# A change to a kernel

A Trainium2 kernel in raw Bass. Each change is traced through the code before it is run; then its result is given, and at the end why.

## The inputs

From the reference program:

~~~python
D_MODEL = 1024
BATCH = 1
SEQ = 256
DEPTH = 1
N_MEM = 256
EPS = 1e-6
MLSTM_HEADS = 4
MLSTM_HEAD_DIM = D_MODEL // MLSTM_HEADS
MLSTM_DIM = MLSTM_HEADS * MLSTM_HEAD_DIM
MLSTM_CHUNK = 128
CONV_WIDTH = 4
SGU_GROUPS = 8
SGU_GROUP_DIM = D_MODEL // SGU_GROUPS
SGU_DIM = SGU_GROUPS * SGU_GROUP_DIM
SGU_CHUNK = 128
N_BRANCH = 2
IN_WIDTHS = (2 * MLSTM_DIM, MLSTM_DIM, MLSTM_DIM, MLSTM_HEADS, MLSTM_HEADS, SGU_DIM, SGU_DIM, N_BRANCH * D_MODEL)
IN_DIM = sum(IN_WIDTHS)
SPLIT_POINTS = tuple(int(s) for s in np.cumsum(IN_WIDTHS)[:-1])
XATTN_HEADS = 4
XATTN_HEAD_DIM = D_MODEL // XATTN_HEADS
XATTN_DIM = XATTN_HEADS * XATTN_HEAD_DIM
MOE_GROUPS = 4
EXPERTS_PER_GROUP = 8
N_EXPERTS = MOE_GROUPS * EXPERTS_PER_GROUP
MOE_TOPK = 2
EXPERT_FF = D_MODEL // 2
MOE_BLOCK = 128
GRID_W = 64
CTX_LEN = 256
D_HYENA = 512
HYENA_ORDER = 2
FILTER_EMB = 33
FILTER_WIDTH = 64
FILTER_TARGET = 1e-2
FAST_DECAY_PCT = 0.3
SLOW_DECAY_PCT = 1.5
N_HEADS = 4
HEAD_DIM = 64
def setup_inputs(seed=0):
    out = dict(first_inputs(seed))
    for name, value in second_inputs(seed + 1).items():
        if name != "x":
            out[name + "_2"] = value
    return out
def setup_inputs(seed=0):
    import zlib
    import numpy as np
    out = dict(_drawn_inputs(seed))
    spreads = {}
    factors = {'norm_mix_g': 3.42,
     'b_gate': 8.0,
     'conv_b': 48.899,
     'mh_norm_g': 4.691,
     'sgu_norm_g': 5.064,
     'b_s': 4.104,
     'norm_x_g': 7.07,
     'norm_mem_g': 8.0,
     'b_rg': 64.0,
     'b_re': 37.744,
     'norm_f_g': 8.532,
     'b_ada_2': 3.325,
     'g_mix_post_2': 34.407,
     'g_ffn_pre_2': 2.725,
     'g_ffn_post_2': 36.074,
     'hy_conv_b_2': 28.69,
     'hy_f_b1_2': 18.183,
     'hy_f_b2_2': 19.125,
     'hy_f_b3_2': 4.639,
     'hy_f_freq_2': 25.343,
     'lambda_q1_2': 3.177,
     'lambda_k1_2': 170.824,
     'att_subln_g_2': 39.624,
     'norm_moe_g': 8.0,
     'w_rg': 3.051,
     'w_re': 3.004,
     'w1': 2.82,
     'g_mix_pre_2': 2.772,
     'hy_f_w1_2': 3.161,
     'hy_f_w2_2': 2.89,
     'hy_f_w3_2': 3.025,
     'lambda_q2_2': 8.0,
     'lambda_k2_2': 64.0}
    for name, (base, spread) in spreads.items():
        noise = np.random.default_rng([zlib.crc32(name.encode()), seed]).standard_normal(out[name].shape)
        drawn = base * np.exp(spread * noise) if base else spread * noise
        out[name] = __import__('jax').numpy.asarray(drawn.astype(out[name].dtype))
    for name, factor in factors.items():
        out[name] = (out[name] * factor).astype(out[name].dtype)
    return out
~~~

## The kernel

This version passes the check below. Parts that the changes do not touch are left out, as marked.

~~~python
from collections import deque
from contextlib import ExitStack
import concourse.bass as bass
from concourse import mybir
ALU = mybir.AluOpType
ACT = mybir.ActivationFunctionType
AX_X = mybir.AxisListType.X
F32 = mybir.dt.float32
F32R = mybir.dt.float32r
I32 = mybir.dt.int32
P = 128
D = 1024
KD = D // P
N = 256
NT = N // P
EPS = 1e-6
H = 4
# ... lines 18 to 25 left out
DHY = 512
# ... lines 27 to 82 left out
    before = len(units)
# ... lines 84 to 103 left out
def two_blocks(nc, w, out):
# ... lines 105 to 120 left out
    with ExitStack() as ctx:
# ... lines 122 to 131 left out
        arena, arena_parts = both("arena", [P, 16384])
# ... lines 133 to 135 left out
        ident = sb("ident", [P, P])
        ones = sb("ones", [P, P])
        before = sb("before", [P, P])
# ... lines 139 to 162 left out
        PS = [ctx.enter_context(nc.psum_tensor(f"bank{b}", [P, 512], F32)) for b in range(8)]
# ... lines 164 to 212 left out
        Kall = tiles(4096, 4, DHY)
# ... lines 214 to 216 left out
        kT4 = tiles(4096, H, 512)
# ... lines 218 to 291 left out
        for name in ("E_ready G_ready O_rms On_ready SVn_ready Y_ready Z_ready a_ready choice_ready "
                     "comb2_ready comb_ready consts count_ready if_zeros gmoe_in ctx_in decay_cols dexp dmax down filt_arg "
                     "filt_in squared hid_ones fw3_in filt_sin gate_rows hF_ready h_rms if_ready lam_dot lam_exp lam_in mem_in "
                     "misc_in norm_hat norm_rms out_stored p_ready qk_ready order_ready pick_ready G2_ready O_ms O_clamped rope_done rope_in "
# ... lines 296 to 346 left out
            def did(ins, on=None, hold=True):
                which, value = on if isinstance(on, tuple) else (chain if on is None else on, None)
                ins.then_inc(which, 1)
                if value is None:
                    value = count[id(which)] = count.get(id(which), 0) + 1
                if hold:
                    eng.wait_ge(which, value)
# ... lines 354 to 358 left out
        def full(eng, name):
            b, n = JOB[name]
            eng.wait_ge(bank_full[b], n + 1)
            return PS[b]
# ... lines 363 to 368 left out
        def free(name):
            return bank_free[JOB[name][0]], JOB[name][1] + 1
        @block.tensor
        def _(pe):
# ... lines 373 to 375 left out
            def take(name, bank=None):
                b = jobs[0] % 8 if bank is None else bank
                if bank is None:
# ... lines 379 to 385 left out
            def give(name, mm):
                mm.then_inc(bank_full[JOB[name][0]], 1)
                given.append(JOB[name])
# ... lines 389 to 470 left out
            def turn_block(name, src, t, g):
                ps = take(name)
                for j in range(4):
                    mm = pe.transpose(ps[:, j * P:(j + 1) * P], src[:, t, (4 * g + j) * P:(4 * g + j + 1) * P], ident[:])
                give(name, mm)
            def turn(names, src, hats=None, tiles_of=range(NT)):
                for t in tiles_of:
# ... lines 478 to 481 left out
            def stay_busy(n, ps=PS[7]):
                for _ in range(n):
                    pe.transpose(ps[:, 0:P], ident[:], ident[:])
            pe.wait_ge(s["consts"], 9)
            stay_busy(10)
            turn([f"mixT{i}" for i in range(4)], hat0, hats=0, tiles_of=(0,))
            pe.wait_ge(s["sheet1_in"], 16 * len(SHEET1))
            ps = take("sheet1")
            give("sheet1", pe.transpose(ps[:, 0:S1_ROWS], sheet[0:S1_ROWS, :], ident[0:S1_ROWS, 0:S1_ROWS]))
            turn([f"mixT{i}" for i in range(4)], hat0, hats=0, tiles_of=(1,))
# ... lines 492 to 503 left out
            def ada_sum(j):
# ... lines 505 to 509 left out
                else:
                    for c in range(4):
                        mm = pe.transpose(ps[:, c * P:(c + 1) * P], parts[:, c * P:(c + 1) * P], ident[:])
# ... lines 513 to 535 left out
            give("sheet2", pe.transpose(ps[:, 0:S2_ROWS], sheet[0:S2_ROWS, :], ident[0:S2_ROWS, 0:S2_ROWS]))
            pe.wait_ge(s["gate_rows"], 3)
            ps = take("ifcols")
            for i, src in enumerate((rows[0:H, 3, 0:N], rows[0:H, 3, N:2 * N])):
                for t in range(NT):
                    mm = pe.transpose(ps[:, (2 * i + t) * H:(2 * i + t + 1) * H], src[:, t * P:(t + 1) * P], ident[0:H, 0:H])
            give("ifcols", mm)
            def scores(h):
                ps = take(f"mrow{h}")
                give(f"mrow{h}", pe.matmul(ps[:, 0:N], ident[0:H, h:h + 1].broadcast_to([H, P]), rows[0:H, 3, 2 * N:3 * N],
# ... lines 546 to 586 left out
            for i in range(2):
                ps = take(f"ws{i}")
                for j in range(4):
                    mm = pe.transpose(ps[:, j * P:(j + 1) * P], ws[:, 4 * i + j, :], ident[:])
# ... lines 591 to 639 left out
            turn(xT, hat2, hats=4, tiles_of=(0,))
# ... lines 641 to 643 left out
            turn(xT, hat2, hats=4, tiles_of=(1,))
# ... lines 645 to 665 left out
            def weights_turned(h):
                pe.wait_ge(s["p_ready"], 2 * (h + 1))
                ps = take(f"xpT{h}")
                for m in range(NT):
                    for t in range(NT):
                        mm = pe.transpose(ps[:, m * N + t * P:m * N + (t + 1) * P], pXs[h % 2][:, t, m * P:(m + 1) * P], ident[:])
# ... lines 672 to 704 left out
            def raw_turn(t):
                emptied(pe, f"xout0_{t}", f"xout1_{t}")
                for g in range(2):
                    name = f"moeT{2 * t + g}"
                    ps = take(name)
                    for j in range(4):
                        mm = pe.transpose(ps[:, j * P:(j + 1) * P], x_columns[t][:, 4 * g + j, :], ident[:])
# ... lines 712 to 716 left out
            def spectrum(n, bank=None):
# ... lines 718 to 721 left out
                ps = take(f"spec{o}{part}{f}", bank)
# ... lines 723 to 764 left out
            def slots_turned(n):
                reach(pe, moe["gate"], n + 1)
                reach(pe, moe["xg"], 2 * n + 2)
                for t in range(NT):
                    mm = pe.transpose(PS[1][:, t * P:(t + 1) * P], gateB[:, t, :], ident[:])
# ... lines 770 to 783 left out
            def turned(n, j):
                reach(pe, moe["h13"], 2 * n + j + 1)
                reach(pe, moe["hid"], 2 * n + j)
                for k in range(KF):
                    mm = pe.transpose(PS[3][:, k * P:(k + 1) * P], h13[:, j, k * P:(k + 1) * P], ident[:])
# ... lines 789 to 872 left out
            for job, _ in p4c:
                take(job)
            for q in range(2):
                quarter_high("p4x", q)
                for job, places in p4c:
                    three_terms(PS[JOB[job][0]], places, q, ctx_parts, weights("p4x", q, KD), KD, HIGH_WEIGHTS)
            for q in range(2):
                quarter_low("p4x", q)
                for job, places in p4c:
                    mm = three_terms(PS[JOB[job][0]], places, q, ctx_parts, weights("p4x", q, KD), KD, LOW_WEIGHTS)
                quarter_read("p4x", q, mm)
            for q in range(2, 4):
                split_quarter("p4x", q, ctx_parts, p4c)
            def token_turn(q):
                if q == 0:
                    turn([f"hT{i}" for i in range(4)], hatH, hats=8)
            split_product("p5x", ctx_parts, token_jobs("p5c"), between=token_turn)
            for place in ROW_PLACES:
                high_places.append(place)
                last_in[place] = None
            def half_of_features(q):
                if q in (0, 2):
                    pe.wait_ge(act_low, 30 + q)
            for j in range(3):
                split_product(f"p{j}", hT_parts, [(f"hy{j}_{c}", [(i * N, N, None, (2 * c + i) * P) for i in range(2)]) for c in range(2)],
                              between=half_of_features if j == 0 else None)
            split_tokens("p4", "p4", hT_parts)
            emptied(pe, *jobs_of("hy", 3, 2))
            for t in range(NT):
                for i in range(3):
                    ps = take(f"utok{t}{i}")
                    for j in range(4):
                        mm = pe.transpose(ps[:, j * P:(j + 1) * P], uT[:, 4 * i + j, t:N:2], ident[:])
                    give(f"utok{t}{i}", mm)
            def filler(name, *qs):
                tag = {"p3": "p3", "p5": "p5", "p6": "gg0", "p7": "gg1", "p8": "gg2", "p9": "gg3"}[name]
                for q in qs:
                    split_quarter(name, q, hT_parts, token_jobs(tag), banks=(6, 7))
            def bank(name):
                while jobs[0] % 8 in (6, 7):
                    jobs[0] += 1
                return take(name)
            def transformed(o):
                tabs = unit("dftB", 2, N, 0), unit("dftB", 2, N, 512)
                for parity in range(2):
                    if o:
                        pe.wait_ge(s["Z_ready"], parity + 1)
                    else:
                        emptied(pe, f"utok{parity}0")
                    for part in range(2):
                        ps = bank(f"U{o}{part}{parity}")
                        give(f"U{o}{part}{parity}", pe.matmul(ps[:], tabs[part][:, parity, 0:P], (Z if o else UT)[:, parity, 0:DHY],
                                                              start=True, stop=True))
            def convolved(o):
                tabs = unit("dftB", 1, N, 1024), unit("dftB", 1, N, 1536)
                for parity in range(2):
                    pe.wait_ge(s["Y_ready"], 2 * o + parity + 1)
                    ps = bank(f"conv{o}{parity}")
                    for part, Y in enumerate((Yre, Yother)):
                        mm = pe.matmul(ps[:], tabs[part][:, 0, parity:N:2], Y[:, parity, :], start=(part == 0), stop=(part == 1))
                    give(f"conv{o}{parity}", mm)
                if o:
                    used("dftB")
            transformed(0)
            filler("p3", 0, 1, 2, 3)
            convolved(0)
            transformed(1)
            filler("p5", 0, 1, 2, 3)
            filler("p6", 0)
            convolved(1)
            filler("p6", 1)
            pe.wait_ge(s["Z_ready"], 4)
            for t in range(NT):
                ps = bank(f"zT{t}")
                for j in range(4):
                    mm = pe.transpose(ps[:, j * P:(j + 1) * P], Z[:, t, j * P:(j + 1) * P], ident[:])
                give(f"zT{t}", mm)
            pe.wait_ge(s["rope_done"], 2)
            for t in range(NT):
                ps = bank(f"qT{t}")
# ... lines 953 to 967 stand in the diff
                for i in range(2):
                    ps = take(f"ds{n}{i}", 2 * (n % 2) + i)
                    give(f"ds{n}{i}", pe.matmul(ps[:], qT4[64 * i:64 * i + 64, h, t * P:(t + 1) * P], kT4[64 * i:64 * i + 64, h, :],
                                                start=True, stop=True))
            def turned_weights(n):
                pe.wait_ge(s["a_ready"], n + 1)
                ps = take(f"aT{n}", 4)
                for j in range(4):
                    mm = pe.transpose(ps[:, j * P:(j + 1) * P], P12[:, n % 2, 0, j * P:(j + 1) * P], ident[:])
                give(f"aT{n}", mm)
            def attended(n):
                emptied(pe, f"aT{n}")
                ps = take(f"do{n}", 5)
                for j in range(4):
# ... lines 982 to 987 stand in the diff
                filler(("p7", "p8", "p9")[(n + 1) // 4], (n + 1) % 4)
                turned_weights(n)
                if n:
                    attended(n - 1)
            filler("p9", 1)
            attended(H * NT - 1)
            filler("p9", 2, 3)
            UNIT_END[SLOT["hT"]] = PART_END[-1]
            for place in ROW_PLACES:
                high_places.remove(place)
            for q in range(4):
                place = 4 * hT_place + q
                high_places.append(place)
                last_in[place] = "hT"
            def wide_jobs(tag):
                return [(f"{tag}{half}_{t}", [(0, 512, t, 512 * half)]) for t in range(NT) for half in range(2)]
            emptied(pe, "zT0", "zT1")
            pe.wait_ge(act_low, 34)
            def heads_turned(q):
                if q == 3:
                    pe.wait_ge(s["On_ready"], 8)
                    for t in range(NT):
                        ps = take(f"oT{t}")
                        for j in range(4):
                            mm = pe.transpose(ps[:, j * P:(j + 1) * P], O[:, t, j * P:(j + 1) * P], ident[:])
                        give(f"oT{t}", mm)
            while jobs[0] % 8:
                jobs[0] += 1
            split_product("hyup", zT_parts, wide_jobs("hyo"), 4, between=heads_turned)
            pe.wait_ge(act_low, 36)
            wide = wide_jobs("atto")
            for job, _ in wide[0:2]:
                take(job)
            for q in range(4):
                quarter_ready("attup", q)
                for job, places in wide[0:2]:
                    mm = three_terms(PS[JOB[job][0]], places, q, oT_parts, weights("attup", q, 4), 4)
                    if q == 3:
                        give(job, mm)
            for job, places in wide[2:4]:
                take(job)
                for q in range(4):
                    mm = three_terms(PS[JOB[job][0]], places, q, oT_parts, weights("attup", q, 4), 4)
                    if job == wide[3][0]:
                        if q == 3:
                            give(job, mm)
                        quarter_read("attup", q, mm, q == 3)
                    if job == wide[3][0] and q == 1:
                        pe.wait_ge(s["comb2_ready"], 2)
                        turn([f"c2T{i}" for i in range(4)], comb2, tiles_of=(0,))
                if job == wide[2][0]:
                    give(job, mm)
            def mixed_out(t, j, q, terms):
                return three_terms(PS[JOB[f"mo{j}_{t}"][0]], [(0, 512, t, 0)], q, comb2T_parts, weights(f"mo{j}", q, KD), KD, terms)
            for j in range(2):
                take(f"mo{j}_0")
                for q in range(4):
                    quarter_high(f"mo{j}", q)
                    if j == 0 and q in (0, 2):
                        pe.wait_ge(act_low, 37 + q // 2)
                    mixed_out(0, j, q, HIGH_WEIGHTS)
            pe.wait_ge(s["comb2_ready"], 4)
            turn([f"c2T{i}" for i in range(4)], comb2, tiles_of=(1,))
            def low_terms(j):
                for q in range(4):
                    quarter_low(f"mo{j}", q)
                    mm = mixed_out(0, j, q, LOW_WEIGHTS)
                give(f"mo{j}_0", mm)
            def second_tile(j, *qs):
                for q in qs:
                    mm = mixed_out(1, j, q, TERMS)
                    if q == 3:
                        give(f"mo{j}_1", mm)
                    quarter_read(f"mo{j}", q, mm, q == 3)
            low_terms(0)
            pe.wait_ge(act_low, 40)
            take("mo0_1")
            second_tile(0, 0, 1)
            low_terms(1)
            second_tile(0, 2, 3)
            take("mo1_1")
            second_tile(1, 0, 1)
            turn([f"fT{i}" for i in range(4)], hat1, hats=10, tiles_of=(0,))
# ... lines 1071 to 1073 left out
            for j in range(EARLY):
                take(f"gut{j}_0")
                for q in range(4):
# ... lines 1077 to 1080 left out
                    if j == EARLY - 1 and q == 2:
                        turn([f"fT{i}" for i in range(4)], hat1, hats=10, tiles_of=(1,))
# ... lines 1083 to 1095 left out
            def hidden_turned(j):
                emptied(pe, f"gut{j}_0", f"gut{j}_1")
                ps = take(f"guT{j}")
                for c in range(2):
                    for t in range(NT):
                        mm = pe.transpose(ps[:, c * N + t * P:c * N + (t + 1) * P], hidden_tok[:, 2 * j + t, c * P:(c + 1) * P], ident[:])
# ... lines 1102 to 1138 left out
        def _(dve):
# ... lines 1140 to 1170 left out
            def hat(dst, src, tiles_of=range(NT), by_place=False):
                for t in tiles_of:
# ... lines 1173 to 1193 left out
            did(dve.tensor_reduce(pick[:], ident[:].rearrange("p (g r) -> p r g", g=4)[:, 0:2 * H, :], AX_X, ALU.add), s["pick_ready"])
# ... lines 1195 to 1855 left out
        def _(act):
            did = chained(act, act_chain)
            norms, highs = [0], [0]
            def split_high(count=4):
                for _ in range(count):
                    n = highs[0]
                    highs[0] += 1
                    if n < len(SPLIT):
# ... lines 1864 to 1874 left out
                        act.activation(high, src, ACT.Copy).then_inc(high_ready, 1)
            def split_activations(names, parts, plain=actT, which=range(4)):
                for i in which:
                    emptied(act, names[i])
                    act.activation(eighth(i, parts[0]), eighth(i, plain), ACT.Copy).then_inc(act_high, 1)
            def split_banks(names, parts, places, k=4):
                for name, place in zip(names, places):
                    ps = full(act, name)
                    act.activation(parts[0][place], ps[:].rearrange("p (k n) -> p k n", k=k), ACT.Copy).then_inc(act_high, 1)
            def rms(src, dst, tiles_of=range(NT)):
                for t in tiles_of:
# ... lines 1886 to 1934 left out
            did(act.activation(if_parts, ps[:, 0:N], ACT.Copy), free("iftok"))
# ... lines 1936 to 1948 left out
            for j in range(2):
                if j:
                    split_high()
                for t in range(NT):
                    nm = f"v{j}_{t}"
                    ps = full(act, nm)
                    did(act.activation(V(t, j)[:, :, 0:DH], ps[:].rearrange("p (h n) -> p h n", h=2), ACT.Copy), free(nm))
# ... lines 1956 to 2003 left out
            def ada(j):
# ... lines 2005 to 2007 left out
                did(act.activation(ada_parts(j), ps[:], ACT.Copy), free(f"adaA{j}"), hold=False)
# ... lines 2009 to 2017 left out
            def values(j, tiles_of=range(NT)):
                for t in tiles_of:
                    nm = f"xv{j}_{t}"
                    ps = full(act, nm)
                    did(act.activation(V2[:, t, j * 512:(j + 1) * 512], ps[:], ACT.Copy), free(nm))
# ... lines 2023 to 2049 left out
            for i in range(4):
                nm = f"xq{i // 2}_{i % 2}"
                ps = full(act, nm)
                did(act.activation(qT2[:, 2 * i:2 * i + 2, :], ps[:].rearrange("p (k n) -> p k n", k=2), ACT.Copy), free(nm))
# ... lines 2054 to 2080 left out
            def raw_turned(i):
                t, g = divmod(i, 2)
                ps = full(act, f"moeT{i}")
                did(act.activation(actT[:, 4 * g:4 * g + 4, t * P:(t + 1) * P], ps[:].rearrange("p (k n) -> p k n", k=4), ACT.Copy),
                    free(f"moeT{i}"), hold=False)
            def rms_of_x(t):
# ... lines 2087 to 2097 left out
                did(act.activation(hat3[:, t, :].rearrange("p (k q) -> p k q", k=KD), x[:, t, :].rearrange("p (q k) -> p k q", k=KD),
                                   ACT.Copy, scale=msq[:, n, 1:2]), s["moe_hat"], hold=False)
# ... lines 2100 to 2106 left out
            def spectrum(o, part):
                full(act, f"spec{o}{part}1")
                for f in range(2):
                    nm = f"spec{o}{part}{f}"
                    ps = full(act, nm)
                    did(act.activation(spectra[:, f, o, part, :], ps[:], ACT.Copy), free(nm), hold=False)
# ... lines 2113 to 2121 left out
            def gt(n):
# ... lines 2123 to 2125 left out
                act.activation(gate_rest, PS[1][:, 0:N], ACT.Copy, accum_out=slot_gate).then_inc(moe["gt"], 1)
            def h(n, j):
                reach(act, moe["upped"], 2 * n + j + 1)
                reach(act, moe["turned"], 2 * n)
                act.activation(h13[:, j, :].rearrange("p (k q) -> p k q", k=KF),
                               PS[2][:].rearrange("p (q k) -> p k q", k=KF), ACT.Copy).then_inc(moe["h13"], 1)
# ... lines 2132 to 2134 left out
                act.activation(silT[:, j], PS[3][:].rearrange("p (k a c) -> p k a c", k=KF, a=2)[:, :, 0, :], ACT.Silu)\
                   .then_inc(moe["sil"], 1)
            def high(n, half):
                reach(act, moe["down"], 2 * n + half + 1)
                reach(act, moe["gt"], n + 1)
                reach(act, moe["scattered"], 4 * n)
                act.activation(yB[0][:, half * 512:(half + 1) * 512], PS[4 + half][:], ACT.Copy, scale=slot_gate)\
                   .then_inc(moe[f"y{half}"], 1)
            def step(n, col, after, before):
                h(n, 0)
                if not after and before:
                    spectrum(1, 1)
                sil(n, 0)
                gt(n)
                if after and not before:
                    split_activations([f"ctxT{i}" for i in range(4)], ctx_parts, hcT)
                h(n, 1)
                sil(n, 1)
                high(n, 0)
                high(n, 1)
            def alone(n, col):
                step(n, col, False, False)
            def settle(passes):
                act.wait_ge(moe["gt"], PAIRS * passes)
                if passes > 1:
                    act.wait_ge(moe["acc"], 4 * PAIRS * passes)
            pass_program(act, settle, step, alone)
            split_high(3)
            act.wait_ge(moe["acc"], 4 * PAIRS)
            rms(x, tiles(2048, NT, D), (0,))
            split_high(1)
            rms(x, tiles(2048, NT, D), (1,))
            for t in range(NT):
                act.wait_ge(s["x_new"], t + 1)
                rms(x, hatH, (t,))
            split_high(4)
            hT = [f"hT{i}" for i in range(4)]
            for n in (1, 3):
                t, g = divmod(n, 2)
                ps = full(act, hT[n])
                for j in range(4):
                    k = 4 * g + j
                    did(act.activation(hT_plain[:, k, t * P:(t + 1) * P], ps[:, j * P:(j + 1) * P], ACT.Identity,
                                       scale=gsc[:, 0, k:k + 1], bias=adaT[:, k, 0:1]), free(hT[n]) if j == 3 else None, hold=False)
            split_activations(hT, hT_parts, hT_plain, (0, 2, 1, 3))
            def evicted(tag, dst, first=0):
                for t in range(NT):
                    name = f"{tag}_{t}"
                    ps = full(act, name)
                    did(act.activation(dst[:, first + t, :], ps[:], ACT.Copy), free(name), hold=False)
            evicted("p4c", Kall, NT)
            split_high(4)
            evicted("p5c", Vall, NT)
            split_high(4 * 4)
            evicted("p4", Kall)
            def even_halves(o):
                for part in range(2):
                    ps = full(act, f"U{o}{part}0")
                    did(act.activation(evens[:, part, :], ps[:], ACT.Copy), free(f"U{o}{part}0"), hold=False)
            for t in range(NT):
                for i in (1, 2):
                    ps = full(act, f"utok{t}{i}")
                    did(act.activation(UT[:, t, i * 512:(i + 1) * 512], ps[:], ACT.Copy), free(f"utok{t}{i}"), hold=False)
            even_halves(0)
            split_high(4)
            evicted("p3", Q)
            split_high(2)
            even_halves(1)
            split_high(2)
            evicted("p5", Vall)
            def tile_places(k):
                return [(slice(None), slice(0, 4), slice(t * P, (t + 1) * P)) for t in range(NT)]
            split_banks(["zT0", "zT1"], zT_parts, [(slice(None), slice(0, 4), slice(t, N, 2)) for t in range(NT)])
            def gate_columns(j):
                act.wait_ge(s["Y_ready"], 4)
                for t in range(NT):
                    nm = f"gg{j}_{t}"
                    ps = full(act, nm)
                    did(act.activation(G2[:, t, j * 512:(j + 1) * 512], ps[:], ACT.Copy), free(nm), hold=False)
            full(act, "qT1")
# ... lines 2215 to 2226 stand in the diff
                act.wait_ge(s["dmax"], n + 1)
                if n >= 2:
                    full(act, f"aT{n - 2}")
                for i in range(2):
                    nm = f"ds{n}{i}"
                    ps = full(act, nm)
                    did(act.activation(P12[:, n % 2, i, :], ps[:], ACT.Exp, scale=0.125, bias=stat[:, o + 2 + i:o + 3 + i],
                                       accum_out=stat[:, o + 4 + i:o + 5 + i]), s["dexp"])
# ... lines 2235 to 2245 stand in the diff
                did(act.activation(aT[:, n % 2], ps[:].rearrange("p (k n) -> p k n", k=4), ACT.Copy), free(f"aT{n}"), hold=False)
            split_high(1)
            act.wait_ge(s["O_clamped"], 1)
            for n in range(H * NT):
                h, t = divmod(n, NT)
                o = Oc[:, t, h * DV:(h + 1) * DV]
                did(act.activation(o, o, ACT.Square, scale=OSCALE, accum_out=stat[:, 32 + n:33 + n]), s["O_rms"] if n == 7 else None)
            split_high(2)
            act.wait_ge(s["O_ms"], 1)
            did(act.activation(stat[:, 32:40], stat[:, 32:40], ACT.Sqrt), s["O_rms"])
            gate_columns(3)
            split_high(3)
            def gates(t):
                for half in range(2):
                    emptied(act, f"gg{2 * half}_{t}", f"gg{2 * half + 1}_{t}")
                    g = G2[:, t, half * D:(half + 1) * D]
                    did(act.activation(g, g, ACT.Sigmoid), s["G2_ready"], hold=False)
            gates(0)
            split_banks(["oT0", "oT1"], oT_parts, tile_places(4))
            split_high(2)
            gates(1)
            did(act.activation(stat[:, 58:59], eps[:, 0:1], ACT.Sqrt))
            split_high()
            def eighths(t):
                return [(slice(None), slice(4 * g, 4 * g + 4), slice(t * P, (t + 1) * P)) for g in range(2)]
            split_banks(["c2T0", "c2T1"], comb2T_parts, eighths(0))
            split_high()
            split_banks(["c2T2", "c2T3"], comb2T_parts, eighths(1))
            fT = [f"fT{i}" for i in range(4)]
            def modulated(names, dst, n):
                t, g = divmod(n, 2)
                ps = full(act, names[n])
                for j in range(4):
                    k = 4 * g + j
                    did(act.activation(dst[:, k, t * P:(t + 1) * P], ps[:, j * P:(j + 1) * P], ACT.Identity,
                                       scale=gsc[:, 2, k:k + 1], bias=adaT[:, 16 + k, 0:1]), free(names[n]) if j == 3 else None, hold=False)
            rms_of_banks("mo", 0, hat1)
            split_high(1)
            act.wait_ge(s["x_new"], 4)
            rms(x, hat1, (0,))
            split_high(2)
            modulated(fT, ff_plain, 1)
            split_activations(fT, ff_parts, ff_plain, (0, 1))
            split_high(1)
            rms_of_banks("mo", 1, hat1)
            split_high(2)
            act.wait_ge(s["x_new"], 6)
            rms(x, hat1, (1,))
            split_high(2)
            modulated(fT, ff_plain, 3)
            split_activations(fT, ff_parts, ff_plain, (2, 3))
            def first_silu(j, t):
                ps = full(act, f"gut{j}_{t}")
                did(act.activation(ffs[:, t, 256 * j:256 * (j + 1)], ps[:, 0:256], ACT.Silu), s["gut_silu"], hold=False)
            for j in range(EARLY):
                for t in range(NT):
                    first_silu(j, t)
                split_high()
            def hidden_highs(j):
                emptied(act, f"up{j}")
                for f in (2 * j, 2 * j + 1):
                    act.activation(ff_high(f), ffT[:, f, :], ACT.Copy).then_inc(hidden_high, 1)
            def early_highs(j):
                ps = full(act, f"guT{j}")
                for c in range(2):
                    act.activation(ff_high(2 * j + c), ps[:, c * N:(c + 1) * N], ACT.Copy).then_inc(early_high, 1)
            for j in range(EARLY, FC // 2):
                split_high()
                ps = full(act, f"gate{j}")
                if j < 2 * EARLY:
                    emptied(act, *[f"gut{i}_{j - EARLY}" for i in range(EARLY)])
                else:
                    emptied(act, f"up{j - 2}")
                did(act.activation(ffs[:, j % 2, :], ps[:], ACT.Silu), free(f"gate{j}"))
                if j > EARLY:
                    hidden_highs(j - 1)
                if EARLY < j <= 2 * EARLY:
                    early_highs(j - EARLY - 1)
            split_high()
            hidden_highs(FC // 2 - 1)
# ... lines 2326 to 2329 left out
        def _(pool):
# ... lines 2331 to 2333 left out
            did(pool.memset(ident[:], 0.0))
# ... lines 2335 to 2337 left out
            pool.affine_select(out=ident[:], in_=ident[:], compare_op=ALU.not_equal, fill=1.0, base=0, pattern=[[-1, P]],
# ... lines 2339 to 2419 left out
            def rotate(v, tiles_of=range(NT)):
                for t in tiles_of:
# ... lines 2422 to 2430 left out
                    did(pool.tensor_tensor(a, a, b, ALU.add), s["rope_done"])
# ... lines 2432 to 2436 left out
            rotate(Kall)
# ... lines 2438 to 2547 left out
~~~

## The check

Each version is built for the chip and then run in the instruction-level simulator with its race detector on. The run must end, and the outputs must be finite and agree with the reference within bounds. A version can fail by a data race, a semaphore race, a deadlock, NaN or inf, wrong values, a read of memory that it has not written, or a refusal by the build. The simulator fills memory that was never written with NaN and refuses most reads of bytes that still belong to an earlier tile. The race detector takes semaphore waits and drains, with what follows from them, as order. Queue order serves between TensorE's matmuls and transposes, except in the row-tile case below; on another engine it does not order a compute instruction's write after an earlier compute instruction's read, whatever the distance. It also counts as data races, when nothing orders them, two engines on one PSUM bank and 32-partition quadrant, reads included; two matmuls from different row tiles of one tiling mode into one bank and quadrant; and two Pool instructions in which different Q7 cores both read or both write the same 16 partitions, the cores being counted from each operand's start partition. A wait on an engine's compute instruction covers its earlier compute instructions. Most reads of SBUF or PSUM bytes last written under another tensor's name are refused, padding included.

## Change 1, to the kernel above

~~~diff
--- before.py
+++ after.py
@@ -953,15 +953,18 @@
                 for h in range(H):
                     mm = pe.transpose(ps[:, h * P:(h + 1) * P], Q[:, t, h * P:(h + 1) * P], ident[:])
                 give(f"qT{t}", mm)
-            filler("p6", 2, 3)
-            for t in (2, 3, 0, 1):
-                ps = bank(f"kT{t}")
-                if t < NT:
-                    pe.wait_ge(s["rope_done"], 3 + t)
-                for h in range(H):
-                    mm = pe.transpose(ps[:, h * P:(h + 1) * P], Kall[:, t, h * P:(h + 1) * P], ident[:])
-                give(f"kT{t}", mm)
-            filler("p7", 0)
+            def keys_turned(*tiles_of):
+                for t in tiles_of:
+                    ps = bank(f"kT{t}")
+                    if t < NT:
+                        pe.wait_ge(s["rope_done"], 3 + t)
+                    for h in range(H):
+                        mm = pe.transpose(ps[:, h * P:(h + 1) * P], Kall[:, t, h * P:(h + 1) * P], ident[:])
+                    give(f"kT{t}", mm)
+            keys_turned(2, 3)
+            filler("p6", 2)
+            keys_turned(0, 1)
+            filler("p6", 3)
             emptied(pe, *jobs_of("qT", 2), *jobs_of("kT", 4))
             def dscores(n):
                 h, t = divmod(n, NT)
@@ -982,6 +985,7 @@
                     mm = pe.matmul(ps[:, 0:DV], aT[:, n % 2, j, :], Vall[:, j, n // NT * DV:(n // NT + 1) * DV], start=(j == 0), stop=(j == 3))
                 give(f"do{n}", mm)
             dscores(0)
+            filler("p7", 0)
             for n in range(H * NT):
                 if n + 1 < H * NT:
                     dscores(n + 1)
@@ -2215,12 +2219,15 @@
             for t in range(NT):
                 ps = full(act, f"qT{t}")
                 did(act.activation(qT4[:, :, t * P:(t + 1) * P], ps[:].rearrange("p (h n) -> p h n", h=H), ACT.Copy), free(f"qT{t}"), hold=False)
+            def keys(*tiles_of):
+                full(act, f"kT{tiles_of[-1]}")
+                for t in tiles_of:
+                    ps = full(act, f"kT{t}")
+                    did(act.activation(kT4[:, :, t * P:(t + 1) * P], ps[:].rearrange("p (h n) -> p h n", h=H), ACT.Copy), free(f"kT{t}"), hold=False)
+            keys(2, 3)
             split_high(2)
+            keys(0, 1)
             gate_columns(0)
-            full(act, "kT1")
-            for t in (2, 3, 0, 1):
-                ps = full(act, f"kT{t}")
-                did(act.activation(kT4[:, :, t * P:(t + 1) * P], ps[:].rearrange("p (h n) -> p h n", h=H), ACT.Copy), free(f"kT{t}"), hold=False)
             split_high(2)
             def exponentials(n):
                 o = 8 + 8 * (n % 2)
@@ -2235,11 +2242,11 @@
                     act.sem_inc(free(nm)[0], 1)
             exponentials(0)
             for n in range(H * NT):
+                if n % 4 == 2:
+                    gate_columns(1 + n // 4)
                 if n + 1 < H * NT:
                     exponentials(n + 1)
                 split_high(1)
-                if n % 4 == 2:
-                    gate_columns(1 + n // 4)
                 ps = full(act, f"aT{n}")
                 if n >= 2:
                     full(act, f"do{n - 2}")
~~~

### Trace

1. Hunks in order.
 - PE: the fixed sequence `filler("p6", 2, 3)`, kT2, kT3, kT0, kT1, `filler("p7", 0)` becomes kT2, kT3, p6 quarter 2, kT0, kT1, p6 quarter 3. It touches the rotating banks 0..5, banks 6 and 7, `Kall` and `rope_done`.
 - PE: `filler("p7", 0)` now follows `dscores(0)`.
 - ACT: the single `full(act, "kT1")` ahead of all four copies into `kT4` is replaced by `keys(2, 3)`, then `split_high(2)`, then `keys(0, 1)`, then `gate_columns(0)`. Each `keys` call waits only on its own last tile.
 - ACT loop: `gate_columns(1 + n // 4)` at n = 2 and n = 6 moves ahead of `exponentials(n + 1)` and `split_high(1)`.

2. Last hunk: can ACT now block at `gate_columns(1)` for a bank that PE cannot fill? gg1 is given by `filler` for p7 quarter 3, in PE trip n = 2, after `dscores(3)`. That quarter needs its high part split by ACT, and the n = 2 `split_high(1)` now comes later. In the old code ACT ran `split_high(2)` and then `gate_columns(0)`, which needs p6 quarter 3. So, taking the split list in order of use, those splits reached p6 quarter 3 at least. In that tightest case the following `split_high(2)` covers p7 quarters 0 and 1, trip 0 covers quarter 2 and trip 1 covers quarter 3. The move therefore leaves quarter 3 split in time. At n = 6 the count is p8 quarters 0 to 3 in trips 2 to 5 at the latest, and gg2 needs p8 quarter 3, so that also holds. `dscores(3)` uses banks 2 and 3, last held by ds1, which ACT read in `exponentials(1)` during trip 0.

3. Does `dscores(0)` ahead of p7 quarter 0 upset the bank jobs? ds0 takes banks 0 and 1 explicitly, while p7 uses `banks=(6, 7)`. The per-bank order is unchanged. p7 must find gg0 emptied, and ACT reaches `gate_columns(0)` after `keys(0, 1)`, needing only p6 quarter 3, which PE issues before `emptied(pe, ...)`. The VectorE low-part splits are in left-out lines. Within the printed lines no cycle appears.

4. The removed wait. The old ACT code was:
 `full(act, "kT1")`
 `for t in (2, 3, 0, 1):` ... `did(act.activation(kT4[:, :, t * P:(t + 1) * P], ...`
 kT1 is the last of the four transposes, so its full count meant that PE had finished reading every tile of `Kall`, tiles 0 and 1 included. In the new code the first wait is `full(act, "kT3")`, which covers only tiles 2 and 3. Is there a reason that the copies needed tiles 0 and 1 read?

5. The two buffers are declared as
 `Kall = tiles(4096, 4, DHY)`
 `kT4 = tiles(4096, H, 512)`
 with H = 4 and DHY = 512. Both come from the same helper at the same offset and shape, 4 × 512 elements per partition. The body of `tiles` is in left-out lines, but the same arguments name the same place. Thus `kT4[:, h, n]` is the same element as `Kall[:, h, n]`.

6. Run `keys(2, 3)`. For t = 2 the destination is `kT4[:, :, 256:384]`, and for t = 3 it is `kT4[:, :, 384:512]`, for all four h. With offset 4096 the written elements are 4096+256..4607, 4608+256..5119, 5120+256..5631 and 5632+256..6143. In `Kall` terms these are columns 256 to 511 of tiles 0, 1, 2 and 3. Tiles 2 and 3 have been read, because kT3 is full. Tiles 0 and 1 need not have been: PE reads them in `keys_turned(0, 1)`, issued after p6 quarter 2.

7. Does something else order the ACT write against the readers and writers of tiles 0 and 1?
 - Pool: `rotate(Kall)` works in place on tiles 0 and 1 (`pool.tensor_tensor(a, a, b, ALU.add)` into `rope_done`), and PE waits for `rope_done` 3 and 4 only just before kT0 and kT1. The chain to the ACT write is kT3 full, preceded on PE by qT0 and qT1, which need only `pe.wait_ge(s["rope_done"], 2)`, the two tiles of Q. So Pool may still be rotating tile 0 or tile 1 when ACT writes columns 256 to 511. The printed ACT lines hold no wait on `rope_done`. The rotation's exact columns are in left-out lines; heads 2 and 3 of the transposed keys occupy 256 to 511, so a rotation of every head touches them.
 - PE: its read for kT0 waits on `rope_done` 3 and on its bank. Counting banks 0 to 5, the six names before kT0 are zT0, zT1, qT0, qT1, kT2 and kT3, so kT0 reuses zT0's bank and kT1 reuses zT1's. Neither waits for ACT's copy of kT2 or kT3.

8. Step 7 leaves one indirect PE edge to examine. If p6 quarter 2 needs a split from ACT's `split_high(2)`, now placed after `keys(2, 3)`, PE's kT0 read would be ordered after the ACT write. Then PE would read bytes already replaced by the transposed keys: wrong, but ordered. The split lead is not fully visible. The lower bound from step 2 puts p6 quarters 2 and 3 there in the tightest case, while a greater lead leaves the PE read unordered. This edge does not help Pool: nothing makes Pool's update of tiles 0 and 1 wait for ACT or ACT wait for it. The engines run independently, as the Trainium skill's architecture overview says, and unsynchronized access to the same memory is a hazard.

9. Remaining places. `keys(0, 1)` writes columns 0 to 255 after kT1 is full, when all `Kall` reads are finished, so it is sound on its own. The `free` increments follow each bank's job order, and the copies keep their legal PSUM-to-SBUF form. The low half of the arena gains no new name.

10. Weighing: the certain fault is that `kT4` columns 256 to 511 overwrite `Kall` tiles 0 and 1 before these are transposed. Values would be wrong too, but the overlap with Pool's in-place rotation, and possibly with PE's reads, is unordered, and a race detector should report it before the outputs are compared. The forecast is a data race in SBUF at the ACT copies of kT2 and kT3.

Verdict before the run: it fails with a data race (chance of passing: 4 in 100).

### Result

The version failed with a data race.

~~~text
RaceCondition: Single-core race (core 0)
WRITE(arena) without proper synchronization with prior op READ(arena) which is PE instruction #4031, but this WRITE is only synchronized with PE instructions through #4016.
Prior Instruction I-5446 :  PE Matmult out=[dt.float32@bank1_set+256:[[512, 128], [1, 128]]] in=[dt.float32@ident_set:[[128, 128], [1, 128]], dt.float32@arena_set+4352:[[16384, 128], [1, 128]]] start_tensor_calc=True stop_tensor_calc=True is_transpose=True tile_size=(128, 128) tile_position=(0, 0) 
Current Instruction I-11510 : ACT Activation wait:S[bank_full5]>=26 out=[dt.float32@arena_set+4352:[[16384, 128], [512, 4], [1, 128]]] in=[dt.float32@bank5_set:[[512, 128], [1, 512]], 0, 1, 0] func=ActivationFunctionType.Copy  update:S[bank_free5]++1
~~~

## Trying a fix

Steps 4 to 8 found this. The write at `arena` +4352 from bank 5 is the kT2 copy; the read from +4352 into bank 1 at +256 is head 2 of kT0, PE #4031, beyond #4016. All four copies must follow kT1, with `split_high(2)` ahead of that wait.

~~~diff
--- before.py
+++ after.py
@@ -2225,7 +2225,6 @@
                     ps = full(act, f"kT{t}")
                     did(act.activation(kT4[:, :, t * P:(t + 1) * P], ps[:].rearrange("p (h n) -> p h n", h=H), ACT.Copy), free(f"kT{t}"), hold=False)
-            keys(2, 3)
             split_high(2)
-            keys(0, 1)
+            keys(2, 3, 0, 1)
             gate_columns(0)
             split_high(2)
~~~

The last tile named is 1, so `keys` waits for kT1 before any write into `kT4`; that covers every read of `Kall` and, through `rope_done` 4, Pool's rotation. The splits p6 quarters 2 and 3 may need come before that wait, so PE can reach kT1. The interleaved transposes, later p7 quarter and earlier gate columns stay. The remaining risk is a deadlock through unseen VectorE low splits at `gate_columns(1)`, which seems smaller than the chance of passing. Chance of passing: 82 in 100.

The patched version passed the check.

The pass confirms that one wait for kT1 ahead of the four copies suffices; the patched version was not run on a chip. The patch cures the fault and gives up the early copies of tiles 2 and 3, which no longer overlap p6 quarter 2. That `split_high(2)` had to come first was a guess at the left-out split list. The deadlock risk at `gate_columns(1)` did not show. No hunk was tested alone.

## Why change 1 failed

A write over bytes that another engine reads needs synchronization with the last of those reads; the check's race rule decides the case. Before the change, `full(act, "kT1")` gave it ahead of all four copies: kT1 is the last transpose of `Kall`, and the Trainium skill's TensorE page says that matmuls complete in program order. A chip would be exposed too: the overview page calls unsynchronized access to the same memory a real hazard (not run).

The trace in hindsight. The forecast was right. Steps 4 to 6 decided it: the removed kT1 wait, the shared bytes and the written runs.

Step 10 is false in "overwrite `Kall` tiles 0 and 1 before these are transposed", which it calls certain: for the reported pair, the tile 0 read is the prior operation and the write comes after it, unordered. Its "Values would be wrong too" rests on the same claim and was not shown: the message reports a race and no wrong value.

Step 10 also ranks Pool first and has "possibly with PE's reads"; the named pair is exactly such a PE read. Step 8's doubt is settled for that pair: no order was found.

The Pool overlap rests on left-out rotation lines and is not named by the run. The patched version orders that rotation too: PE waits for `rope_done` 3 and 4 before kT0 and kT1, and ACT waits for kT1.

To carry over. When one wait ahead of a group of copies is split into earlier, narrower waits, check whether the destination shares bytes with data that another engine has still to read or write, and map each copy's strided runs onto that data: here a block of two key tiles overwrote parts of all four.
